# Start-up of the block: packed loading of the first three weight units, interleaved first projections, later norm statistics, and more instructions held in program order

A Trainium2 kernel in Tile, reviewed for correctness before it was run.

## The reference

~~~python
import jax, jax.numpy as jnp
from jax import lax
import numpy as np
D_MODEL = 1024
BATCH = 1
SEQ = 512
DEPTH = 1
F_WIDTH = D_MODEL
F_GROUPS = 4
F_GROUP_DIM = F_WIDTH // F_GROUPS
M_WIDTH = 2 * D_MODEL
M_HEADS = 4
M_HEAD_DIM = M_WIDTH // M_HEADS
QKV_BLOCK = 4
CONV_K = 5
CHUNK = 128
N_BRANCHES = 2
EPS = 1e-6
IN_COLS = 2 * F_WIDTH + 3 * M_WIDTH + N_BRANCHES * D_MODEL
kernel_name = "hybrid_fnet_mlstm_gated_block"
def rmsnorm(x, w):
    xf = x.astype(jnp.float32)
    y = xf * lax.rsqrt(jnp.mean(xf * xf, axis=-1, keepdims=True) + EPS)
    return (y * w.astype(jnp.float32)).astype(x.dtype)
def fourier_mix(xf):
    b, s, _ = xf.shape
    xg = xf.astype(jnp.float32).reshape(b, s, F_GROUPS, F_GROUP_DIM)
    y = jnp.fft.fft2(xg, axes=(1, 3), norm="ortho").real
    return y.reshape(b, s, F_WIDTH).astype(xf.dtype)
def block_diag_proj(x, w):
    b, s, width = x.shape
    xb = x.reshape(b, s, width // QKV_BLOCK, QKV_BLOCK)
    return jnp.einsum('bsnc,ncd->bsnd', xb, w).reshape(b, s, width)
def centred_dwconv(x, w, bias):
    y = lax.conv_general_dilated(
        x, w[:, None, :], window_strides=(1,),
        padding=[(CONV_K // 2, CONV_K // 2)],
        dimension_numbers=('NWC', 'WIO', 'NWC'),
        feature_group_count=x.shape[-1])
    return y + bias
def mlstm_chunkwise(q, k, v, i_pre, log_f):
    b, h, s, d = q.shape
    nc = s // CHUNK
    def to_chunks(t):
        t = t.reshape(b, h, nc, CHUNK, *t.shape[3:])
        return jnp.moveaxis(t, 2, 0)
    xs = (to_chunks(q), to_chunks(k), to_chunks(v), to_chunks(i_pre), to_chunks(log_f))
    lower = jnp.tril(jnp.ones((CHUNK, CHUNK), dtype=bool))
    def step(carry, inp):
        c_st, n_st, m_st = carry
        qt, kt, vt, it, ft = inp
        bcum = jnp.cumsum(ft, axis=-1)
        dmat = bcum[..., :, None] - bcum[..., None, :] + it[..., None, :]
        dmat = jnp.where(lower, dmat, -jnp.inf)
        m_t = jnp.maximum(bcum + m_st[..., None], jnp.max(dmat, axis=-1))
        s_mat = jnp.einsum('bhtd,bhsd->bhts', qt, kt) * jnp.exp(dmat - m_t[..., None])
        inter = jnp.exp(bcum + m_st[..., None] - m_t)
        num = (jnp.einsum('bhts,bhsd->bhtd', s_mat, vt)
               + inter[..., None] * jnp.einsum('bhvk,bhtk->bhtv', c_st, qt))
        den = jnp.sum(s_mat, axis=-1) + inter * jnp.einsum('bhk,bhtk->bht', n_st, qt)
        h_out = num / jnp.maximum(jnp.abs(den), jnp.exp(-m_t))[..., None]
        g = bcum[..., -1]
        w_log = g[..., None] - bcum + it
        m_new = jnp.maximum(g + m_st, jnp.max(w_log, axis=-1))
        decay = jnp.exp(g + m_st - m_new)
        ws = jnp.exp(w_log - m_new[..., None])
        c_new = decay[..., None, None] * c_st + jnp.einsum('bhs,bhsv,bhsk->bhvk', ws, vt, kt)
        n_new = decay[..., None] * n_st + jnp.einsum('bhs,bhsk->bhk', ws, kt)
        return (c_new, n_new, m_new), h_out
    init = (jnp.zeros((b, h, d, d), jnp.float32),
            jnp.zeros((b, h, d), jnp.float32),
            jnp.zeros((b, h), jnp.float32))
    _, hs = lax.scan(step, init, xs)
    return jnp.moveaxis(hs, 0, 2).reshape(b, h, s, d)
def setup_inputs(seed: int = 0) -> dict:
    key = jax.random.key(seed)
    ks = jax.random.split(key, 24)
    def nrm(k, shape, scale):
        return jax.random.normal(k, shape, jnp.float32) * scale
    gate_in = 3 * M_WIDTH
    f_bias = jnp.broadcast_to(jnp.linspace(3.0, 6.0, M_HEADS, dtype=jnp.float32), (DEPTH, M_HEADS))
    nb = M_WIDTH // QKV_BLOCK
    return {
        "x": nrm(ks[0], (BATCH, SEQ, D_MODEL), 1.0),
        "norm_w": 1.0 + nrm(ks[1], (DEPTH, D_MODEL), 0.02),
        "w_in": nrm(ks[2], (DEPTH, D_MODEL, IN_COLS), D_MODEL ** -0.5),
        "w_fourier": nrm(ks[3], (DEPTH, F_WIDTH, D_MODEL), F_WIDTH ** -0.5),
        "conv_w": nrm(ks[4], (DEPTH, CONV_K, M_WIDTH), CONV_K ** -0.5),
        "conv_b": nrm(ks[5], (DEPTH, M_WIDTH), 0.02),
        "w_q": nrm(ks[6], (DEPTH, nb, QKV_BLOCK, QKV_BLOCK), QKV_BLOCK ** -0.5),
        "w_k": nrm(ks[7], (DEPTH, nb, QKV_BLOCK, QKV_BLOCK), QKV_BLOCK ** -0.5),
        "w_v": nrm(ks[8], (DEPTH, nb, QKV_BLOCK, QKV_BLOCK), QKV_BLOCK ** -0.5),
        "w_igate_fwd": nrm(ks[9], (DEPTH, gate_in, M_HEADS), 0.1 * gate_in ** -0.5),
        "b_igate_fwd": nrm(ks[10], (DEPTH, M_HEADS), 0.1),
        "w_fgate_fwd": nrm(ks[11], (DEPTH, gate_in, M_HEADS), 0.1 * gate_in ** -0.5),
        "b_fgate_fwd": f_bias + nrm(ks[12], (DEPTH, M_HEADS), 0.01),
        "w_igate_bwd": nrm(ks[13], (DEPTH, gate_in, M_HEADS), 0.1 * gate_in ** -0.5),
        "b_igate_bwd": nrm(ks[14], (DEPTH, M_HEADS), 0.1),
        "w_fgate_bwd": nrm(ks[15], (DEPTH, gate_in, M_HEADS), 0.1 * gate_in ** -0.5),
        "b_fgate_bwd": f_bias + nrm(ks[16], (DEPTH, M_HEADS), 0.01),
        "hnorm_w": 1.0 + nrm(ks[17], (DEPTH, M_WIDTH), 0.02),
        "skip_w": 1.0 + nrm(ks[18], (DEPTH, M_WIDTH), 0.02),
        "w_mlstm": nrm(ks[19], (DEPTH, M_WIDTH, D_MODEL), M_WIDTH ** -0.5),
        "w_out": nrm(ks[20], (DEPTH, D_MODEL, D_MODEL), D_MODEL ** -0.5),
        "final_norm_w": 1.0 + nrm(ks[21], (D_MODEL,), 0.02),
    }
def reference(x, norm_w, w_in, w_fourier, conv_w, conv_b, w_q, w_k, w_v,
              w_igate_fwd, b_igate_fwd, w_fgate_fwd, b_fgate_fwd,
              w_igate_bwd, b_igate_bwd, w_fgate_bwd, b_fgate_bwd,
              hnorm_w, skip_w, w_mlstm, w_out, final_norm_w):
    bsz, seq, _ = x.shape
    split_points = np.cumsum([F_WIDTH, F_WIDTH, M_WIDTH, M_WIDTH, M_WIDTH]).tolist()
    def to_heads(t):
        return jnp.transpose(t.reshape(bsz, seq, M_HEADS, M_HEAD_DIM), (0, 2, 1, 3)).astype(jnp.float32)
    for l in range(DEPTH):
        h = rmsnorm(x, norm_w[l])
        proj = h @ w_in[l]
        x_f, z_f, x_m, z_m, o_m, g_logits = jnp.split(proj, split_points, axis=-1)
        y_a = (fourier_mix(x_f) * jax.nn.silu(z_f)) @ w_fourier[l]
        x_c = jax.nn.silu(centred_dwconv(x_m, conv_w[l], conv_b[l]))
        q = block_diag_proj(x_c, w_q[l])
        k = block_diag_proj(x_c, w_k[l])
        v = block_diag_proj(x_m, w_v[l])
        qkv = jnp.concatenate([q, k, v], axis=-1)
        i_fwd = jnp.transpose(qkv @ w_igate_fwd[l] + b_igate_fwd[l], (0, 2, 1)).astype(jnp.float32)
        f_fwd = jax.nn.log_sigmoid(jnp.transpose(qkv @ w_fgate_fwd[l] + b_fgate_fwd[l], (0, 2, 1)).astype(jnp.float32))
        i_bwd = jnp.transpose(qkv @ w_igate_bwd[l] + b_igate_bwd[l], (0, 2, 1)).astype(jnp.float32)
        f_bwd = jax.nn.log_sigmoid(jnp.transpose(qkv @ w_fgate_bwd[l] + b_fgate_bwd[l], (0, 2, 1)).astype(jnp.float32))
        qh = to_heads(q) * (M_HEAD_DIM ** -0.5)
        kh = to_heads(k)
        vh = to_heads(v)
        h_fwd = mlstm_chunkwise(qh, kh, vh, i_fwd, f_fwd)
        h_bwd = jnp.flip(mlstm_chunkwise(jnp.flip(qh, 2), jnp.flip(kh, 2), jnp.flip(vh, 2),
                                         jnp.flip(i_bwd, 2), jnp.flip(f_bwd, 2)), 2)
        h_cell = jnp.transpose(h_fwd + h_bwd, (0, 2, 1, 3))
        h_cell = h_cell * jax.nn.sigmoid(o_m.astype(jnp.float32)).reshape(bsz, seq, M_HEADS, M_HEAD_DIM)
        h_cell = h_cell * lax.rsqrt(jnp.mean(h_cell * h_cell, axis=-1, keepdims=True) + EPS)
        h_cell = h_cell.reshape(bsz, seq, M_WIDTH).astype(x.dtype) * hnorm_w[l]
        y_b = ((h_cell + skip_w[l] * x_c) * jax.nn.silu(z_m)) @ w_mlstm[l]
        g_a, g_b = jnp.split(jax.nn.sigmoid(g_logits), N_BRANCHES, axis=-1)
        x = x + (g_a * y_a + g_b * y_b) @ w_out[l]
    return rmsnorm(x, final_norm_w)
_drawn_inputs = setup_inputs
def setup_inputs(seed=0):
    import zlib
    import numpy as np
    out = dict(_drawn_inputs(seed))
    spreads = {}
    factors = {'norm_w': 3.095,
     'conv_b': 3.349,
     'w_igate_fwd': 3.915,
     'b_igate_fwd': 64.0,
     'w_fgate_fwd': 8.0,
     'w_igate_bwd': 3.878,
     'b_igate_bwd': 26.019,
     'w_fgate_bwd': 8.0,
     'hnorm_w': 53.285,
     'skip_w': 25.273,
     'final_norm_w': 7.58}
    for name, (base, spread) in spreads.items():
        noise = np.random.default_rng([zlib.crc32(name.encode()), seed]).standard_normal(out[name].shape)
        drawn = base * np.exp(spread * noise) if base else spread * noise
        out[name] = __import__('jax').numpy.asarray(drawn.astype(out[name].dtype))
    for name, factor in factors.items():
        out[name] = (out[name] * factor).astype(out[name].dtype)
    return out
~~~

## The kernel before

This version passed the check below.

Parts that the change does not touch are left out, as marked.

~~~python
import math
from contextlib import ExitStack
import concourse.bass as bass
import concourse.tile as tile
from concourse import mybir
from concourse._compat import with_exitstack
F32 = mybir.dt.float32
F32R = mybir.dt.float32r
AF = mybir.ActivationFunctionType
ALU = mybir.AluOpType
AX = mybir.AxisListType
S = 512
D = 1024
P = 128
NH = 4
EPS = 1e-6
NRAW = 3
NG = 16
NB = 5
JOBS = (10, 13, 16, 22, 26, 29, 34, 37, 42, 45, 51, 56, 60)
NWARM = 13
XO = (4, 5, 6, 7, 8, 9, 10, 11, 12, 13, 14, 15, 0, 1, 2, 3)
NU0 = 3
SSQ_AT, RB_AT = (2, 2), (2, 6)
LOAD_AT, FOLD_AT, CONV_AT, DRAIN_AT = 5, 8, 4, 12
Z_FIRST = 3
LOW = ("ones", "mhalf", "warm", "vecs", "raw", "whi", "wlo", "consts", "rb", "rc", "rr", "ss", "fss", "gb")
HIGH = ("sz0", "sz1", "so0", "so1", "t2k")
V_NW, V_CB, V_CW, V_HN, V_SK = 0, 8, 24, 104, 120
V_WQ, V_WV, V_WK, V_WKR, V_END = 136, 200, 264, 328, 584
C_ID, C_MASK, C_BSEL, C_SEL, C_END = 0, 128, 160, 168, 296
F_CC, F_ST, F_ROW, F_END = 0, 514, 1026, 1155
@with_exitstack
def hybrid_block(ctx: ExitStack, tc, xT, xn, units, blocks, vecs, gates, gbias, consts, dft, fnw, out):
    nc = tc.nc
    te, ve, se, gp = nc.tensor, nc.vector, nc.scalar, nc.gpsimd
    pools = {}
    def open_pool(key, side):
        guard = tc.tile_pool(name=f"pool_{key}", bufs=1, side=side, reuse_waits="tile")
        pools[key] = (guard, guard.__enter__())
    def close_pool(key):
        pools.pop(key)[0].__exit__(None, None, None)
    open_pool("low", "left")
    open_pool("work", "left")
    open_pool("edge", "right")
    pools["edge"][1].tile([P, 24], F32, tag="edge", name="edge", bufs=1)
    open_pool("high", "right")
    open_pool("wide", "right")
    ps = ctx.enter_context(tc.tile_pool(name="ps", bufs=4, space=bass.MemoryType.PSUM))
    dram = ctx.enter_context(tc.tile_pool(name="sums", bufs=1, space=bass.MemoryType.DRAM))
    count = [0]
    def tl(tag, shape, dtype=F32, bufs=1, pool=None, shift=0):
        count[0] += 1
        if pool is None:
            pool = "wide" if tag[:2] in ("sa", "sb") else "gw" if tag in ("gwh", "gwl") else "low" if tag in LOW else "high" if tag in HIGH else "work"
        n = math.prod(shape[1:])
        t = pools[pool][1].tile([shape[0], -(-(n + shift) // 64) * 64], dtype, tag=tag, name=f"{tag}_{count[0]}", bufs=bufs)
# ... lines 58 to 60 left out
        names = "abcd"[: len(shape) - 1]
        return t.rearrange(f"p ({' '.join(names)}) -> p {' '.join(names)}", **dict(zip(names, shape[1:])))
    def bank(tag, cols=512, rows=P):
        count[0] += 1
        return ps.tile([rows, cols], F32, tag=tag, name=f"{tag}_{count[0]}", bufs=4)
    def t2k(dtype=F32, cols=S):
        return tl("t2k", [P, cols], dtype, bufs=3)
    def hi_of(dst, src, scale=1.0):
        se.activation(dst, src, AF.Copy, scale=scale)
    def lo_of(dst, src, hi):
        ve.tensor_tensor(out=dst, in0=src, in1=hi.bitcast(F32), op=ALU.subtract)
    def pin(ins, on=True):
        return tc.keep_in_program_order(ins) if on else ins
    def mm3(acc, wh, wl, xh, xl, start, stop, pinned=False, group=True):
        skip = {} if group else {"skip_group_check": True}
        pin(te.matmul(acc, wh, xh, start=start, stop=False, **skip), pinned)
        te.matmul(acc, wh, xl, start=False, stop=False, **skip)
        te.matmul(acc, wl, xh, start=False, stop=stop, **skip)
    sums = {(b, k): dram.tile([P, 4 * S], F32, tag=f"sum{b}{k}", name=f"sum{b}{k}") for b in range(NB) for k in range(4)}
    def blk(n, name):
        cs = slice((n % 4) * S, (n % 4 + 1) * S)
        if name[0] == "s":
            return sums[n // 4, int(name[1]) - 1][:, cs]
        return blocks[n // 4, {"a11": 0, "a12": 1, "a21": 2, "a22": 3}[name]][:, cs]
    seq = []
    for n in range(NG):
        seq += [(n, "a11"), (n - 1, "s3"), (n, "s1"), (n, "a12"), (n, "s2"), (n - 1, "a22"), (n, "s4")]
    seq = [blk(n, name) for n, name in seq if n >= 0]
    plan = [[units[i]] for i in range(64)] + [seq[i : i + 2] for i in range(0, len(seq), 2)]
    first_pair, last_pair = 64, len(plan)
    plan += [[blk(NG - 1, "s3")], [units[64]], [blk(NG - 1, "a22")]] + [[units[i]] for i in range(65, 72)]
    for name in ("a11", "s1", "a12", "s2", "s4", "s3", "a22"):
        src = sums[4, int(name[1]) - 1] if name[0] == "s" else blocks[4, {"a11": 0, "a12": 1, "a22": 3}[name]]
        plan += [[src[:, 1024 * n : 1024 * n + 1024]] for n in range(2)]
    nplan = len(plan)
    raws, items = {}, []
    state = {"raw": 0, "split": 0, "job": 0, "at": 0}
    def fetch():
        i = state["raw"]
        if i < nplan:
            raws[i] = tl("raw", [P, 1024], bufs=NRAW)
            if len(plan[i]) == 1:
                w = plan[i][0].shape[1]
                pin(nc.sync.dma_start(raws[i][:, 0:w], plan[i][0]))
            else:
                for n, src in enumerate(plan[i]):
                    pin(nc.sync.dma_start(raws[i][:, n * S : (n + 1) * S], src))
            state["raw"] += 1
    def raw_unit(i):
        while state["raw"] <= i:
            fetch()
        return raws.pop(i)
    def prepare():
        i = state["split"]
        r = raw_unit(i)
        extra = i >= first_pair and i % 4 >= 2
        hi = tl("gwh" if extra else "whi", [P, 1024], F32R, bufs=2)
        lo = tl("gwl" if extra else "wlo", [P, 1024], F32R, bufs=2)
        w = 1024 if len(plan[i]) == 2 else plan[i][0].shape[1]
        hi_of(hi[:, 0:w], r[:, 0:w])
        lo_of(lo[:, 0:w], r[:, 0:w], hi[:, 0:w])
        items.append((hi, lo))
        state["split"] += 1
        fetch()
    def sum_job(i):
        if i < 4 * NB:
            pin(nc.sync.dma_start(sums[i // 4, i % 4], blocks[i // 4, (2, 0, 0, 1)[i % 4]], max_dma_last_dim=4 * S * 4))
        if i > 0:
            b, k = (i - 1) // 4, (i - 1) % 4
            src = (blocks[b, 3], sums[b, 0], blocks[b, 2], sums[b, 1])[k]
            pin(gp.dma_start(sums[b, k], src, accum_op=ALU.add, max_dma_last_dim=4 * S * 4))
    def next_job():
        if state["job"] <= 4 * NB:
            sum_job(state["job"])
            state["job"] += 1
    def unit():
        i = state["split"]
        if state["at"] < len(JOBS) and i >= JOBS[state["at"]]:
            state["at"] += 1
            next_job()
        while len(items) < (4 if "gw" in pools else 2) and state["split"] < nplan:
            prepare()
        return items.pop(0)
    ones = tl("ones", [P, P])
    gp.memset(ones, 1.0)
    mhalf = tl("mhalf", [P, 1])
    gp.memset(mhalf, -0.5)
    warm = tl("warm", [P, 1])
    se.activation(warm, mhalf, AF.Silu)
    junk = bank("wk")
    for n in range(NWARM):
        te.matmul(junk[:, 0:P], ones, ones, start=True, stop=True)
    vc = tl("vecs", [P, V_WKR])
    def col(o):
        return vc[:, o : o + 1]
    xt = [tl(f"{('vhi', 'vlo')[k // 4]}{k % 4}", [P, S]) for k in range(8)]
    nc.sync.dma_start(vc[:, 0:8], vecs[:, 0:8])
    x_hi = [tl(f"hhi{k}", [P, 2, S], F32R) for k in range(4)]
    x_lo = [tl(f"hlo{k}", [P, 2, S], F32R) for k in range(4)]
    def hv(t, k):
        return t[k // 2][:, k % 2, :]
    def load_x(k):
        nc.sync.dma_start(xt[k], xT[k])
        hi_of(hv(x_hi, k), xt[k], scale=col(V_NW + k))
        ve.scalar_tensor_tensor(out=hv(x_lo, k), in0=xt[k], scalar=col(V_NW + k), in1=hv(x_hi, k).bitcast(F32),
                                op0=ALU.mult, op1=ALU.subtract)
    def load_part(i, n):
        if n == 0:
            raws[i] = tl("raw", [P, 1024], bufs=NRAW)
            if i < 2:
                items.append((tl("whi", [P, 1024], F32R, bufs=2), tl("wlo", [P, 1024], F32R, bufs=2)))
            else:
                items.append((tl("so0", [P, 1024], F32R), tl("so1", [P, 1024], F32R)))
        hs = slice(n * 256, (n + 1) * 256)
        nc.sync.dma_start(raws[i][:, hs], units[i][:, hs])
        hi_of(items[i][0][:, hs], raws[i][:, hs])
        lo_of(items[i][1][:, hs], raws[i][:, hs], items[i][0][:, hs])
    state["raw"] = state["split"] = NU0
    for k in range(8):
        load_x(k)
        if k % 2 == 0:
            for i in range(NU0):
                load_part(i, k // 2)
    for i in range(NU0):
        raws.pop(i)
    ident_c = tl("consts", [P, C_END])
    wkr = tl("a_col", [P, 16, 4, 4])
    nc.sync.dma_start(ident_c[:, 0:C_MASK], consts[:, 0:C_MASK])
    fetch()
    nc.sync.dma_start(vc[:, 8:V_WKR], vecs[:, 8:V_WKR])
    fetch()
    nc.sync.dma_start(wkr, vecs[:, V_WKR:V_END].rearrange("p (i c d) -> p i c d", i=16, c=4))
    nc.sync.dma_start(ident_c[:, C_MASK:C_END], consts[:, C_MASK:C_END])
    ident = ident_c[:, C_ID : C_ID + P]
    mask = ident_c[:, C_MASK : C_MASK + 32]
    def wview(name):
        return vc[:, name : name + 64].rearrange("p (i d) -> p i d", i=16)
    sqs = []
    for g in range(2):
        part = []
        for k in range(4):
            sq = tl(f"{('sa', 'sb')[g]}{k}", [P, S])
            se.activation(sq, xt[4 * g + k], AF.Square)
            part.append(sq)
        for k in range(1, 4):
            ve.tensor_tensor(out=part[0], in0=part[0], in1=part[k], op=ALU.add)
        sqs.append(part[0])
    w_gate = [tl(f"wf{j}", [P, 16, 32]) for j in range(2)]
    for j in range(2):
        gp.memset(w_gate[j], 0.0)
    m4 = tl("m4", [P, 16, 4])
    prod = tl("em_r", [P, 16, 4, 4])
    ve.tensor_tensor(out=prod, in0=wkr, in1=wview(V_WQ).unsqueeze(2).to_broadcast([P, 16, 4, 4]), op=ALU.mult)
    ve.tensor_reduce(out=m4, in_=prod, axis=AX.X, op=ALU.add)
    ve.tensor_scalar(out=m4, in0=m4, scalar1=float(512.0 ** -0.5), scalar2=None, op0=ALU.mult)
    grep, folded = {}, []
    def load_gates():
        for n, t in enumerate(("vhi0", "vlo0", "vhi1", "vlo1", "vhi2", "vlo2")):
            j, half = n // 2, n % 2
            grep[j, half] = tl(t, [P, 8, 16, 4])
            src = gates[:, j, 8 * half : 8 * half + 8].rearrange("p i (g d) -> p i g d", d=4)
            pin(nc.sync.dma_start(grep[j, half], src))
    folds = []
    def fold_gates(n):
        if n == 0:
            folds.extend([tl("vhi3", [P, 2, 16, 16]), tl("vlo3", [P, 1, 16, 16])])
        j, half = n // 2, n % 2
        hs = slice(8 * half, 8 * half + 8)
        g = grep[j, half]
        w = wview((V_WQ, V_WK, V_WV)[j])[:, hs].unsqueeze(2).to_broadcast([P, 8, 16, 4])
        pin(ve.tensor_tensor(out=g, in0=g, in1=w, op=ALU.mult))
        ve.tensor_reduce(out=folds[j // 2][:, j % 2, hs, :], in_=g, axis=AX.X, op=ALU.add)
        if n == 5:
            folded.append(True)
            f = folds[0]
            ve.tensor_tensor(out=w_gate[0][:, :, 0:16], in0=f[:, 0], in1=f[:, 1], op=ALU.add)
            se.activation(w_gate[1][:, :, 0:16], folds[1][:, 0], AF.Copy)
    gate_ps = bank("wk")
    pending = []
    xm, xc = {}, {}
    def gate_mm(items):
        for a in range(0, len(items), 2):
            for b in range(2):
                p, i = items[a + b]
                for j, r in enumerate((xc[i], xm[i])):
                    rows = slice(32 * (2 * b + j), 32 * (2 * b + j) + 32)
                    te.matmul(gate_ps[rows, :], w_gate[j][:, i, :], r, start=p < 2, stop=p >= 14,
                              tile_position=(0, 32 * (2 * b + j)))
    rb = tl("rb", [P, S])
    rc = tl("rc", [P, 4])
    def norm_rows():
        ssq = bank("wk", cols=4)
        for b in range(4):
            for g in range(2):
                te.matmul(ssq[:, b : b + 1], sqs[g][:, b * P : (b + 1) * P], ones[:, 0:1], start=g == 0, stop=g == 1)
        ve.tensor_scalar(out=rc, in0=ssq, scalar1=1.0 / D, scalar2=EPS, op0=ALU.mult, op1=ALU.add)
        gp.tensor_tensor(out=rc, in0=rc, in1=mhalf[:, 0:1].to_broadcast([P, 4]), op=ALU.pow)
    def norm_bcast():
        diag = tl("sa15", [P, 4, P])
        for b in range(4):
            se.activation(diag[:, b], ident, AF.Copy, scale=rc[:, b : b + 1])
        rbp = bank("wk")
        te.matmul(rbp, ones, diag.rearrange("p b c -> p (b c)"), start=True, stop=True)
        se.activation(rb, rbp, AF.Copy)
    kept = []
    def conv(i):
        p = len(xc)
        src = xm[i]
        cv = t2k()
        cw = [col(V_CW + 5 * i + k) for k in range(5)]
        se.activation(cv, src, AF.Identity, scale=cw[2], bias=col(V_CB + i))
        for k, o, s in ((0, slice(2, 512), slice(0, 510)), (1, slice(1, 512), slice(0, 511)),
                        (3, slice(0, 511), slice(1, 512)), (4, slice(0, 510), slice(2, 512))):
            ve.scalar_tensor_tensor(out=cv[:, o], in0=src[:, s], scalar=cw[k], in1=cv[:, o], op0=ALU.mult, op1=ALU.add)
        xc[i] = tl(f"sb{i}", [P, S])
        se.activation(xc[i], cv, AF.Silu)
        if p >= 12:
            xch, xcl = (tl(f"{t}{i}", [P, S], F32R) for t in ("phi", "plo"))
            hi_of(xch, xc[i])
            lo_of(xcl, xc[i], xch)
            kept.append((xch, xcl))
        pending.append((p, i))
    def proj(hooks={}):
        wh, wl = unit()
        acc = bank("acc")
        for k in range(8):
            if k in hooks:
                hooks[k]()
            ks = slice(k * P, (k + 1) * P)
            mm3(acc, wh[:, ks], wl[:, ks], hv(x_hi, k), hv(x_lo, k), k == 0, k == 7, k in hooks)
        return acc
    def evac(dst, acc, func=None):
        ve.tensor_tensor(out=dst, in0=acc, in1=rb, op=ALU.mult)
        if func:
            se.activation(dst, dst, func)
    sz = []
    def new_sz():
        z2 = [tl(f"sz{n}", [P, 2, S]) for n in range(2)]
        sz.extend(z2[n // 2][:, n % 2, :] for n in range(4))
    def z_unit(d):
        if not sz:
            new_sz()
        evac(sz[d], proj(), AF.Silu)
    ready, waiting = [], []
    for n, (kind, i) in enumerate([("z", 0)] + [("x", i) for i in XO]):
        hooks = {}
        for (at, k), fn in ((SSQ_AT, norm_rows), (RB_AT, norm_bcast)):
            if at == n:
                hooks[k] = fn
        acc = proj(hooks)
        if kind == "z":
            new_sz()
            waiting.append((None, sz[i], acc, AF.Silu))
        else:
            xm[i] = tl(f"sa{i}", [P, S])
            waiting.append((i, xm[i], acc, None))
        if n >= RB_AT[0]:
            for j, *args in waiting:
                evac(*args)
                if j is not None:
                    ready.append(j)
            waiting.clear()
        if n == LOAD_AT:
            load_gates()
        if n >= CONV_AT and ready:
            conv(ready.pop(0))
        while n >= DRAIN_AT and ready:
            conv(ready.pop(0))
        if FOLD_AT <= n < FOLD_AT + 6:
            fold_gates(n - FOLD_AT)
        if folded and len(pending) >= 5:
            gate_mm([pending.pop(0) for _ in range(4)])
    for d in range(1, Z_FIRST):
        z_unit(d)
# ... lines 335 to 337 left out
    mx_r = tl("mx_r", [P, S], F32R)
    bsel = tl("bsel", [P, 8], F32R)
    def gate_chain():
        gb = tl("gb", [64, 2])
        pin(nc.sync.dma_start(gb, gbias))
        graw = t2k()
        se.activation(graw, gate_ps, AF.Copy)
        spare = [tl(t, [64, 2, S]) for t in ("so0", "so1")]
        s0, s1, s2, s3 = spare[0][:, 0, :], spare[0][:, 1, :], spare[1][:, 0, :], spare[1][:, 1, :]
        s4, s5 = tl("wf2", [64, S]), tl("wf3", [64, S])
        ig, z, e, u, w = s0, s1, s2, s3, s4
        for j, t in enumerate((ig, z)):
            sp = bank("acc", rows=64)
            te.matmul(sp, ident_c[:, C_SEL + 64 * j : C_SEL + 64 * j + 64], graw, start=True, stop=True)
            se.activation(t[0:32, :], sp[0:32, :], AF.Identity, bias=gb[0:32, j : j + 1])
            se.activation(t[32:64, ::-1], sp[32:64, :], AF.Identity, bias=gb[32:64, j : j + 1])
# ... lines 354 to 356 left out
        ve.scalar_tensor_tensor(out=w, in0=u, scalar=-1.0, in1=e, op0=ALU.add, op1=ALU.subtract)
        se.activation(u, u, AF.Ln)
        ve.scalar_tensor_tensor(out=w, in0=z, scalar=0.0, in1=w, op0=ALU.min, op1=ALU.add)
        ve.tensor_tensor(out=w, in0=w, in1=u, op=ALU.subtract)
        fc = e
        ve.tensor_tensor_scan(out=fc, data0=ones[0:64, 0:1].to_broadcast([64, S]), data1=w, initial=0.0,
                              op0=ALU.mult, op1=ALU.add)
        a, mx = u, z
        ve.tensor_tensor(out=a, in0=ig, in1=fc, op=ALU.subtract)
        ve.tensor_tensor_scan(out=mx, data0=a, data1=a, initial=0.0, op0=ALU.max, op1=ALU.max)
        ve.tensor_tensor(out=fc, in0=fc, in1=mx, op=ALU.add)
        an, mxn, mn = s5, s0, s4
        for dst, srct in ((an, a), (mxn, mx), (mn, fc)):
            ve.tensor_copy(dst[0:32, :], srct[0:32, :])
            ve.tensor_copy(dst[32:64, ::-1], srct[32:64, :])
        for dst, srct in ((mx_r, mxn), (em_r, mn)):
            se.activation(dst[0:64, :], srct, AF.Copy)
            ve.tensor_tensor(out=dst[64:128, :], in0=srct, in1=dst[0:64, :].bitcast(F32), op=ALU.subtract)
        se.activation(bsel, ident_c[:, C_BSEL : C_BSEL + 8], AF.Copy)
        return an
    def gate_cols(an):
        tp = bank("acc", cols=256)
        for b in range(4):
            te.transpose(tp[:, b * 64 : (b + 1) * 64], an[:, b * P : (b + 1) * P], ident[0:64, 0:64])
        ve.tensor_copy(a_col.rearrange("p b r -> p (b r)"), tp)
    half = tl("half", [P, 2, 2])
    gp.memset(half, 0.0)
    for dr in range(2):
        gp.memset(half[:, dr, dr : dr + 1], 1.0)
    half_r = tl("half_r", [P, 2, P], F32R)
    se.activation(half_r.rearrange("p r (j m) -> p r j m", j=2), half.unsqueeze(3).to_broadcast([P, 2, 2, 64]), AF.Copy)
    u_hi, u_lo = {}, {}
    for h in range(NH):
        c0 = 4 * h
        mb = tl("t2k", [P, 4, 32, 4], bufs=3)
        mh = tl("mhi", [P, 4, P], F32R)
        ml = tl("mlo", [P, 4, P], F32R)
        mk = mask.unsqueeze(1).unsqueeze(3).to_broadcast([P, 4, 32, 4])
        ve.tensor_tensor(out=mb, in0=m4[:, c0 : c0 + 4, :].unsqueeze(2).to_broadcast([P, 4, 32, 4]), in1=mk, op=ALU.mult)
        mbf = mb.rearrange("p i n c -> p i (n c)")
        hi_of(mh, mbf)
        lo_of(ml, mbf, mh)
        xh, xl, qh, ql = [], [], [], []
        for d in range(4):
            if h == 0:
                xh.append(kept[d][0])
                xl.append(kept[d][1])
                continue
            a_, b_ = tl(f"phi{d}", [P, S], F32R), tl(f"plo{d}", [P, S], F32R)
            hi_of(a_, xc[c0 + d])
            lo_of(b_, xc[c0 + d], a_)
            xh.append(a_)
            xl.append(b_)
        for d in range(4):
            acc = bank("wk")
            mm3(acc, mh[:, d, :], ml[:, d, :], xh[d], xl[d], True, True)
            a_, b_ = tl(f"vhi{d}", [P, S], F32R), tl(f"vlo{d}", [P, S], F32R)
            hi_of(a_, acc)
            lo_of(b_, acc, a_)
            qh.append(a_)
            ql.append(b_)
        next_job()
        if h == 0:
# ... lines 420 to 423 left out
        def decay():
            ws = [tl(f"wf{b}", [P, 640]) for b in range(4)]
            for dr in range(2):
                bc = bank("acc")
                te.matmul(bc, bsel[:, 4 * dr + h : 4 * dr + h + 1].to_broadcast([P, P]), mx_r, start=True, stop=True)
                for b in range(4):
                    n = (b + 1) * P
                    o, s = (slice(n, 640), slice(b * P, S)) if dr == 0 else (slice(0, n), slice(0, n))
                    r = 32 * dr + h
                    se.activation(ws[b][:, o], bc[:, s], AF.Exp, scale=-1.0, bias=a_col[:, b, r : r + 1])
# ... lines 434 to 445 left out
        for b in range(4):
            sp = bank("wk")
            bs = slice(b * P, (b + 1) * P)
            for d in range(4):
                mm3(sp, xh[d][:, bs], xl[d][:, bs], qh[d], ql[d], d == 0, d == 3)
            sps.append(sp)
        next_job()
        if h > 0:
            sz.clear()
        else:
            for d in range(Z_FIRST, 4):
                z_unit(d)
            gate_cols(rows)
            ws = decay()
        ops = [bank("acc") for _ in range(4)]
        def o_unit(n):
            wh, wl = unit()
            for k2 in range(2):
                k = 2 * n + k2
                for t in range(4):
                    ts = slice(t * P, (t + 1) * P)
                    ks = slice(k2 * S, (k2 + 1) * S)
                    te.matmul(ops[t], hv(x_hi, k)[:, ts], wh[:, ks], start=k == 0, stop=False)
                    te.matmul(ops[t], hv(x_hi, k)[:, ts], wl[:, ks], start=False, stop=False)
                    te.matmul(ops[t], hv(x_lo, k)[:, ts], wh[:, ks], start=False, stop=k == 7)
        o_unit(0)
        so2 = [tl(f"so{n}", [P, 2, S]) for n in range(2)]
# ... lines 473 to 480 left out
        sf, sb_ = t2k(), t2k()
        for acc, first, rest, off in ((sf, 0, (1, 2, 3), P), (sb_, 3, (2, 1, 0), 0)):
            for b in rest:
                n = (b + 1) * P
                rng = slice(n - P, S) if off else slice(0, n)
                wr = slice(n, 640) if off else slice(0, n)
                if b == rest[0]:
                    full = slice(P, 640) if off else slice(0, S)
                    keep = slice(0, P) if off else slice(n, S)
                    keepw = slice(P, 2 * P) if off else slice(n, S)
                    ve.tensor_copy(acc[:, keep], ws[first][:, keepw])
                    fr = slice(2 * P, 640) if off else slice(0, n)
                    ve.tensor_tensor(out=acc[:, rng], in0=ws[first][:, fr], in1=ws[b][:, wr], op=ALU.add)
# ... lines 494 to 618 left out
    def block():
# ... lines 620 to 622 left out
        return held.pop(0)
    def product(acc, xh, xl, n, first):
        wh, wl = block()
        for k in range(4):
# ... lines 627 to 641 left out
    def group(out0, out1, func=None, then=None):
        X = bank("acc")[:, 0:256]
# ... lines 644 to 648 left out
        Z = bank("wk")[:, 0:256]
        product(Z, t_hi, t_lo, 0, True)
        se.activation(p5, Z, AF.Copy)
        Y = bank("wk")[:, 0:256]
# ... lines 653 to 787 left out
    t0s = {}
    def m_split(key, src):
        shape = [src.shape[0]] + list(src.shape[1:])
        hi, lo = (tl(f"m{key[0]}{x}{key[1]}", shape, F32R, pool="last") for x in "hl")
# ... lines 792 to 795 left out
    for j in range(8):
# ... lines 797 to 815 left out
        else:
            k = j - 4
            hi, lo = m_split(("c", k), ga)
            for n in range(2):
                mb[1 + n, k] = hi[:, 256 * n : 256 * n + 256], lo[:, 256 * n : 256 * n + 256]
            ts = tl("ms", [P, 3, 256], pool="last", bufs=2)
            b12, b21, b22 = gates_a[k][:, 256:512], ga[:, 0:256], ga[:, 256:512]
            ve.scalar_tensor_tensor(out=ts[:, 0], in0=t0s[k], scalar=-1.0, in1=b22, op0=ALU.mult, op1=ALU.subtract)
# ... lines 824 to 829 left out
    for n, (t, half) in enumerate([(0, 0), (1, 0), (2, 1), (3, 1), (2, 0), (3, 0), (0, 1), (1, 1)]):
        res[t, half] = tl(f"yb{n}", [P, S], pool="yb")
        nc.sync.dma_start(res[t, half], xn[t * P : (t + 1) * P, half * S : (half + 1) * S])
    rows = {}
    def part(t, half, cs):
        y = res[t, half][:, cs]
        sq = t2k()[:, 0 : cs.stop - cs.start]
        ss = tl("fss", [P, 1], bufs=4)
        se.activation(sq, y, AF.Square, scale=1.0 / 32.0, accum_out=ss)
        if t not in rows:
            rows[t] = tl("rr", [P, 1], bufs=4)
            gp.tensor_scalar(out=rows[t], in0=ss, scalar1=EPS, scalar2=None, op0=ALU.add)
        else:
            gp.tensor_tensor(out=rows[t], in0=rows[t], in1=ss, op=ALU.add)
        if t == 1 or half == 0:
            ve.tensor_tensor(out=y, in0=y, in1=fn[:, half * S + cs.start : half * S + cs.stop], op=ALU.mult)
    def finish(t):
        r = rows[t]
        gp.tensor_tensor(out=r, in0=r, in1=mhalf, op=ALU.pow)
        for half in range(2):
            y = res[t, half]
            if half == 0:
                se.activation(y, y, AF.Copy, scale=r)
            elif t == 1:
                ve.tensor_scalar(out=y, in0=y, scalar1=r, scalar2=None, op0=ALU.mult)
            else:
                ve.scalar_tensor_tensor(out=y, in0=y, scalar=r, in1=fn[:, half * S : (half + 1) * S], op0=ALU.mult, op1=ALU.mult)
            nc.sync.dma_start(out[t * P : (t + 1) * P, half * S : (half + 1) * S], y)
    full = slice(0, S)
    def wide_product(accs, ms, first, pieces, then):
        ws = [unit() for _ in range(2)]
        for t in range(2):
            ts = slice(t * P, (t + 1) * P)
            for cs in pieces[t]:
                for k in range(4):
                    wh, wl = (v[:, k % 2 * S + cs.start : k % 2 * S + cs.stop] for v in ws[k // 2])
                    h_, l_ = (v[:, ts] for v in ms[k])
                    acc = accs[t, cs.start][:, cs]
                    start, stop = first and k == 0, k == 3
                    te.matmul(acc, h_, wh, start=start, stop=False, skip_group_check=True)
                    te.matmul(acc, h_, wl, start=False, stop=False, skip_group_check=True)
                    te.matmul(acc, l_, wh, start=False, stop=stop, skip_group_check=True)
                then(t, cs)
    def add(accs, t0, half, op, last):
        def then(t, cs):
            y = res[t0 + t, half][:, cs]
            ve.tensor_tensor(out=y, in0=y, in1=accs[t, cs.start][:, cs], op=op)
            if last:
                part(t0 + t, half, cs)
# ... lines 879 to 882 left out
    def banks(tag):
        return {(t, 0): bank(tag) for t in range(2)}
    def both(one, two):
        def then(t, cs):
# ... lines 887 to 891 left out
    X, Z, Y = banks("acc"), banks("wk"), banks("acc")
# ... lines 893 to 898 left out
    W = {(0, 0): bank("wk"), (1, 0): bank("acc"), (1, 256): bank("acc")}
    wide_product(W, blk4(mt, 3), True, [[full], [slice(0, 256), slice(256, S)]], add(W, 0, 1, ALU.subtract, True))
    for key in ("last", "yb", "low", "five", "four", "gw", "high", "edge"):
        close_pool(key)
def _layouts(inputs):
    import numpy as np
    w_in = np.asarray(inputs["w_in"])[0]
    def cols(c0, n=128, perm=None):
        idx = np.arange(c0, c0 + n) if perm is None else perm
        return w_in[:, idx].reshape(8, 128, n).transpose(1, 0, 2).reshape(128, 8 * n)
    def moving(w, c0):
        return [w[2 * i * 128 : (2 * i + 2) * 128, c0 : c0 + 512].reshape(2, 128, 512).transpose(1, 0, 2).reshape(128, 1024)
                for i in range(4)]
    fperm = []
    for g in range(4):
        fperm.append(256 * g + np.arange(128))
        fperm.append(256 * g + np.concatenate([[128], np.arange(255, 128, -1)]))
    us = [cols(4096)] + [cols(2048 + 128 * i) for i in XO]
    for h in range(4):
        z = [cols(4096 + 512 * h + 128 * d) for d in range(4)]
        o = moving(w_in, 6144 + 512 * h)
        us += z[1:] + o if h == 0 else o + z
    wm = np.asarray(inputs["w_mlstm"])[0].reshape(16, 128, 8, 128).transpose(0, 2, 1, 3)
    for q in range(2):
        for n in range(8):
            jc = [(n, k) if n < 4 else (2 * (n % 2) + k // 4, 4 * (n // 2) + k % 4) for k in range(8)]
            us.append(np.concatenate([wm[c, 4 * q + j] for j, c in jc], axis=1))
    pairs = [cols(9216 + 128 * j) for j in range(8)]
    pairs += [cols(128 * j) for j in range(8)]
    pairs += [cols(0, perm=1024 + fperm[j]) for j in (0, 2, 4, 6, 1, 3, 5, 7)]
    pairs += [cols(8192 + 128 * j) for j in range(8)]
    blocks = np.stack(pairs).reshape(4, 4, 2, 128, 2, 512).transpose(0, 2, 4, 3, 1, 5).reshape(4, 4, 128, 2048)
    wf = np.asarray(inputs["w_fourier"])[0][np.concatenate(fperm)]
    us += [wf[:, 128 * j : 128 * j + 128].reshape(8, 128, 128).transpose(1, 0, 2).reshape(128, 1024) for j in range(8)]
    wo = np.asarray(inputs["w_out"])[0]
    last = wo.reshape(2, 4, 128, 2, 512).transpose(3, 0, 2, 1, 4).reshape(1, 4, 128, 2048)
    blocks = np.concatenate([blocks, last])
    units = np.stack(us)
    x = np.asarray(inputs["x"])[0]
    xT = x.T.reshape(8, 128, 512)
    def per_ch(v):
        return np.asarray(v).reshape(-1, 128).T
    def blk(w):
        return np.asarray(w)[0].reshape(16, 128, 4).transpose(1, 0, 2).reshape(128, 64)
    cw = np.asarray(inputs["conv_w"])[0].T.reshape(16, 128, 5).transpose(1, 0, 2).reshape(128, 80)
    wkr = np.repeat(np.asarray(inputs["w_k"])[0].reshape(512, 16), 4, axis=0).reshape(16, 128, 16).transpose(1, 0, 2).reshape(128, 256)
    vecs = np.concatenate([per_ch(inputs["norm_w"][0]), per_ch(inputs["conv_b"][0]), cw, per_ch(inputs["hnorm_w"][0]),
                           per_ch(inputs["skip_w"][0]), blk(inputs["w_q"]), blk(inputs["w_v"]), blk(inputs["w_k"]), wkr], axis=1)
    gw = np.concatenate([np.asarray(inputs[n])[0] for n in ("w_igate_fwd", "w_igate_bwd", "w_fgate_fwd", "w_fgate_bwd")], axis=1)
    gates = np.stack([np.repeat(gw[2048 * j : 2048 * j + 2048].reshape(512, 4, 16).transpose(0, 2, 1).reshape(512, 64), 4, axis=0).reshape(16, 128, 64).transpose(1, 0, 2)
                      for j in range(3)], axis=1)
    gbias = np.zeros((64, 2), np.float32)
    for j, n in enumerate("if"):
        gbias[0:4, j] = np.asarray(inputs[f"b_{n}gate_fwd"])[0]
        gbias[32:36, j] = np.asarray(inputs[f"b_{n}gate_bwd"])[0]
    consts = np.zeros((128, C_END), np.float32)
    consts[:, C_ID : C_ID + 128] = np.eye(128)
    consts[np.arange(128), C_MASK + np.arange(128) // 4] = 1.0
    for dr in range(2):
        for h in range(4):
            consts[32 * dr + h, C_BSEL + 4 * dr + h] = 1.0
            consts[64 + 32 * dr + h, C_BSEL + 4 * dr + h] = 1.0
            for j in range(2):
                for part in range(4):
                    consts[32 * part + 8 * j + 4 * dr + h, C_SEL + 64 * j + 32 * dr + h] = 1.0
    sc = 1.0 / np.sqrt(512.0 * 256.0)
    c = np.arange(256)[:, None]
    k = np.arange(129)[None, :]
    cc = np.concatenate([np.cos(2 * np.pi * (c * k % 256) / 256), np.sin(2 * np.pi * (c * k[:, :128] % 256) / 256)], axis=1)
    p0 = np.arange(128)[:, None]
    pos = [np.cos(2 * np.pi * (p0 * np.arange(0, 257, 2) % 512) / 512), np.cos(2 * np.pi * (p0 * np.arange(1, 256, 2) % 512) / 512),
           np.sin(2 * np.pi * (p0 * np.arange(2, 255, 2) % 512) / 512),
           np.sin(2 * np.pi * ((p0 + 1) * np.arange(1, 256, 2) % 512) / 512)]
    row = np.zeros((128, 129))
    row[0] = np.where(np.arange(129) % 2 == 0, 1.0, -1.0)
    dft = np.concatenate([cc.reshape(2, 128, 257).transpose(1, 0, 2).reshape(128, 514)] + [sc * m for m in pos] + [sc * row],
                         axis=1).astype(np.float32)
    fnw = np.broadcast_to(np.asarray(inputs["final_norm_w"])[None, :], (128, 1024))
    return [("xT", xT), ("xn", x), ("units", units), ("blocks", blocks), ("vecs", vecs), ("gates", gates), ("gbias", gbias),
            ("consts", consts), ("dft", dft), ("fnw", fnw)]
def kernel(**inputs):
    import numpy as np
    import concourse.bacc as bacc
    from concourse.bass_utils import run_bass_kernel_spmd
    nc = bacc.Bacc("TRN2", target_bir_lowering=False, num_devices=1, dynamic_dma_scratch_size=1024)
    arrays, args = {}, []
    for name, a in _layouts(inputs):
        a = np.ascontiguousarray(a)
        arrays[f"in_{name}_dram"] = a
        args.append(nc.dram_tensor(f"in_{name}_dram", a.shape, mybir.dt.from_np(a.dtype), kind="ExternalInput").ap())
    args.append(nc.dram_tensor("out_0_dram", (S, D), F32, kind="ExternalOutput").ap())
    with tile.TileContext(nc, schedule_with_timeline_sim=True) as tc:
        hybrid_block(tc, *args)
    r = run_bass_kernel_spmd(nc, [arrays], core_ids=[0])
    return r.results[0]["out_0_dram"].reshape(1, S, D)
~~~

## The change

The change aims to shorten the start of the kernel. The host packs the first three weight units into `first`, so that one DMA brings a quarter of all three; the first packet and the norm weights are issued from the ScalarE queue while x arrives through SyncE. The three projections then run interleaved over pairs of k in `first_units`, so TensorE can begin on the first two x tiles. Unit 3 is prepared early, the sum-of-squares work moves behind these projections, and several ScalarE and TensorE instructions are pinned so that the scheduler does not pull them ahead of urgent work.

~~~diff
--- before.py
+++ after.py
@@ -20,9 +20,9 @@
 JOBS = (10, 13, 16, 22, 26, 29, 34, 37, 42, 45, 51, 56, 60)
 NWARM = 13
 XO = (4, 5, 6, 7, 8, 9, 10, 11, 12, 13, 14, 15, 0, 1, 2, 3)
 NU0 = 3
-SSQ_AT, RB_AT = (2, 2), (2, 6)
+SSQ_AT, RB_AT = (3, 4), (4, 0)
 LOAD_AT, FOLD_AT, CONV_AT, DRAIN_AT = 5, 8, 4, 12
 Z_FIRST = 3
 LOW = ("ones", "mhalf", "warm", "vecs", "raw", "whi", "wlo", "consts", "rb", "rc", "rr", "ss", "fss", "gb")
 HIGH = ("sz0", "sz1", "so0", "so1", "t2k")
@@ -30,9 +30,9 @@
 V_WQ, V_WV, V_WK, V_WKR, V_END = 136, 200, 264, 328, 584
 C_ID, C_MASK, C_BSEL, C_SEL, C_END = 0, 128, 160, 168, 296
 F_CC, F_ST, F_ROW, F_END = 0, 514, 1026, 1155
 @with_exitstack
-def hybrid_block(ctx: ExitStack, tc, xT, xn, units, blocks, vecs, gates, gbias, consts, dft, fnw, out):
+def hybrid_block(ctx: ExitStack, tc, xT, xn, first, units, blocks, vecs, gates, gbias, consts, dft, fnw, out):
     nc = tc.nc
     te, ve, se, gp = nc.tensor, nc.vector, nc.scalar, nc.gpsimd
     pools = {}
     def open_pool(key, side):
@@ -144,50 +144,49 @@
     ones = tl("ones", [P, P])
     gp.memset(ones, 1.0)
     mhalf = tl("mhalf", [P, 1])
     gp.memset(mhalf, -0.5)
+    xt = [tl(f"{('vhi', 'vlo')[k // 4]}{k % 4}", [P, S]) for k in range(8)]
+    vc = tl("vecs", [P, V_WKR])
+    starts = [tl("raw", [P, 1024], bufs=NRAW)]
+    nc.scalar.dma_start(starts[0][:, 0:768], first[0])
+    nc.scalar.dma_start(vc[:, 0:8], vecs[:, 0:8])
+    nc.sync.dma_start(xt[0], xT[0])
     warm = tl("warm", [P, 1])
-    se.activation(warm, mhalf, AF.Silu)
+    pin(se.activation(warm, mhalf, AF.Silu))
     junk = bank("wk")
     for n in range(NWARM):
         te.matmul(junk[:, 0:P], ones, ones, start=True, stop=True)
-    vc = tl("vecs", [P, V_WKR])
     def col(o):
         return vc[:, o : o + 1]
-    xt = [tl(f"{('vhi', 'vlo')[k // 4]}{k % 4}", [P, S]) for k in range(8)]
-    nc.sync.dma_start(vc[:, 0:8], vecs[:, 0:8])
     x_hi = [tl(f"hhi{k}", [P, 2, S], F32R) for k in range(4)]
     x_lo = [tl(f"hlo{k}", [P, 2, S], F32R) for k in range(4)]
     def hv(t, k):
         return t[k // 2][:, k % 2, :]
-    def load_x(k):
-        nc.sync.dma_start(xt[k], xT[k])
+    def split_x(k):
         hi_of(hv(x_hi, k), xt[k], scale=col(V_NW + k))
         ve.scalar_tensor_tensor(out=hv(x_lo, k), in0=xt[k], scalar=col(V_NW + k), in1=hv(x_hi, k).bitcast(F32),
                                 op0=ALU.mult, op1=ALU.subtract)
-    def load_part(i, n):
-        if n == 0:
-            raws[i] = tl("raw", [P, 1024], bufs=NRAW)
-            if i < 2:
-                items.append((tl("whi", [P, 1024], F32R, bufs=2), tl("wlo", [P, 1024], F32R, bufs=2)))
-            else:
-                items.append((tl("so0", [P, 1024], F32R), tl("so1", [P, 1024], F32R)))
-        hs = slice(n * 256, (n + 1) * 256)
-        nc.sync.dma_start(raws[i][:, hs], units[i][:, hs])
-        hi_of(items[i][0][:, hs], raws[i][:, hs])
-        lo_of(items[i][1][:, hs], raws[i][:, hs], items[i][0][:, hs])
+    firsts = []
     state["raw"] = state["split"] = NU0
-    for k in range(8):
-        load_x(k)
-        if k % 2 == 0:
-            for i in range(NU0):
-                load_part(i, k // 2)
-    for i in range(NU0):
-        raws.pop(i)
+    for names in (("whi", "wlo"), ("whi", "wlo"), ("so0", "so1")):
+        firsts.append([tl(t, [P, 1024], F32R, bufs=2 if t[0] == "w" else 1) for t in names])
+    for n in range(4):
+        if n > 0:
+            starts.append(tl("raw", [P, 1024], bufs=NRAW) if n < 3 else tl("rawx", [P, 768]))
+            nc.sync.dma_start(xt[2 * n], xT[2 * n])
+            nc.sync.dma_start(starts[n][:, 0:768], first[n])
+        nc.sync.dma_start(xt[2 * n + 1], xT[2 * n + 1])
+        split_x(2 * n)
+        for i in range(NU0):
+            src, dst = slice(256 * i, 256 * i + 256), slice(256 * n, 256 * n + 256)
+            hi_of(firsts[i][0][:, dst], starts[n][:, src])
+            lo_of(firsts[i][1][:, dst], starts[n][:, src], firsts[i][0][:, dst])
+        split_x(2 * n + 1)
     ident_c = tl("consts", [P, C_END])
     wkr = tl("a_col", [P, 16, 4, 4])
     nc.sync.dma_start(ident_c[:, 0:C_MASK], consts[:, 0:C_MASK])
-    fetch()
+    prepare()
     nc.sync.dma_start(vc[:, 8:V_WKR], vecs[:, 8:V_WKR])
     fetch()
     nc.sync.dma_start(wkr, vecs[:, V_WKR:V_END].rearrange("p (i c d) -> p i c d", i=16, c=4))
     nc.sync.dma_start(ident_c[:, C_MASK:C_END], consts[:, C_MASK:C_END])
@@ -199,9 +198,9 @@
     for g in range(2):
         part = []
         for k in range(4):
             sq = tl(f"{('sa', 'sb')[g]}{k}", [P, S])
-            se.activation(sq, xt[4 * g + k], AF.Square)
+            pin(se.activation(sq, xt[4 * g + k], AF.Square))
             part.append(sq)
         for k in range(1, 4):
             ve.tensor_tensor(out=part[0], in0=part[0], in1=part[k], op=ALU.add)
         sqs.append(part[0])
@@ -251,17 +250,17 @@
     def norm_rows():
         ssq = bank("wk", cols=4)
         for b in range(4):
             for g in range(2):
-                te.matmul(ssq[:, b : b + 1], sqs[g][:, b * P : (b + 1) * P], ones[:, 0:1], start=g == 0, stop=g == 1)
+                pin(te.matmul(ssq[:, b : b + 1], sqs[g][:, b * P : (b + 1) * P], ones[:, 0:1], start=g == 0, stop=g == 1))
         ve.tensor_scalar(out=rc, in0=ssq, scalar1=1.0 / D, scalar2=EPS, op0=ALU.mult, op1=ALU.add)
         gp.tensor_tensor(out=rc, in0=rc, in1=mhalf[:, 0:1].to_broadcast([P, 4]), op=ALU.pow)
     def norm_bcast():
         diag = tl("sa15", [P, 4, P])
         for b in range(4):
             se.activation(diag[:, b], ident, AF.Copy, scale=rc[:, b : b + 1])
         rbp = bank("wk")
-        te.matmul(rbp, ones, diag.rearrange("p b c -> p (b c)"), start=True, stop=True)
+        pin(te.matmul(rbp, ones, diag.rearrange("p b c -> p (b c)"), start=True, stop=True))
         se.activation(rb, rbp, AF.Copy)
     kept = []
     def conv(i):
         p = len(xc)
@@ -279,8 +278,16 @@
             hi_of(xch, xc[i])
             lo_of(xcl, xc[i], xch)
             kept.append((xch, xcl))
         pending.append((p, i))
+    def first_units():
+        accs = [bank(t) for t in ("acc", "wk", "acc")]
+        for n in range(4):
+            for (wh, wl), acc in zip(firsts, accs):
+                for k in (2 * n, 2 * n + 1):
+                    ks = slice(k * P, (k + 1) * P)
+                    mm3(acc, wh[:, ks], wl[:, ks], hv(x_hi, k), hv(x_lo, k), k == 0, k == 7)
+        return accs
     def proj(hooks={}):
         wh, wl = unit()
         acc = bank("acc")
         for k in range(8):
@@ -301,14 +308,15 @@
         if not sz:
             new_sz()
         evac(sz[d], proj(), AF.Silu)
     ready, waiting = [], []
+    early = first_units()
     for n, (kind, i) in enumerate([("z", 0)] + [("x", i) for i in XO]):
         hooks = {}
         for (at, k), fn in ((SSQ_AT, norm_rows), (RB_AT, norm_bcast)):
             if at == n:
                 hooks[k] = fn
-        acc = proj(hooks)
+        acc = early[n] if n < NU0 else proj(hooks)
         if kind == "z":
             new_sz()
             waiting.append((None, sz[i], acc, AF.Silu))
         else:
@@ -371,9 +379,9 @@
             ve.tensor_copy(dst[32:64, ::-1], srct[32:64, :])
         for dst, srct in ((mx_r, mxn), (em_r, mn)):
             se.activation(dst[0:64, :], srct, AF.Copy)
             ve.tensor_tensor(out=dst[64:128, :], in0=srct, in1=dst[0:64, :].bitcast(F32), op=ALU.subtract)
-        se.activation(bsel, ident_c[:, C_BSEL : C_BSEL + 8], AF.Copy)
+        pin(se.activation(bsel, ident_c[:, C_BSEL : C_BSEL + 8], AF.Copy))
         return an
     def gate_cols(an):
         tp = bank("acc", cols=256)
         for b in range(4):
@@ -933,8 +941,9 @@
     wo = np.asarray(inputs["w_out"])[0]
     last = wo.reshape(2, 4, 128, 2, 512).transpose(3, 0, 2, 1, 4).reshape(1, 4, 128, 2048)
     blocks = np.concatenate([blocks, last])
     units = np.stack(us)
+    first = units[0:3].reshape(3, 128, 4, 256).transpose(2, 1, 0, 3).reshape(4, 128, 768)
     x = np.asarray(inputs["x"])[0]
     xT = x.T.reshape(8, 128, 512)
     def per_ch(v):
         return np.asarray(v).reshape(-1, 128).T
@@ -973,9 +982,9 @@
     row[0] = np.where(np.arange(129) % 2 == 0, 1.0, -1.0)
     dft = np.concatenate([cc.reshape(2, 128, 257).transpose(1, 0, 2).reshape(128, 514)] + [sc * m for m in pos] + [sc * row],
                          axis=1).astype(np.float32)
     fnw = np.broadcast_to(np.asarray(inputs["final_norm_w"])[None, :], (128, 1024))
-    return [("xT", xT), ("xn", x), ("units", units), ("blocks", blocks), ("vecs", vecs), ("gates", gates), ("gbias", gbias),
+    return [("xT", xT), ("xn", x), ("first", first), ("units", units), ("blocks", blocks), ("vecs", vecs), ("gates", gates), ("gbias", gbias),
             ("consts", consts), ("dft", dft), ("fnw", fnw)]
 def kernel(**inputs):
     import numpy as np
     import concourse.bacc as bacc
~~~

## The check

The check is the build for the chip, then a run in the instruction-level simulator with its race detector on. The run must end, and the outputs must be finite and agree with the reference within bounds. The ways it can end:

A. it passes
B. a data race: two accesses to the same memory (SBUF, PSUM or DRAM) that nothing orders, a PSUM bank conflict among them
C. a semaphore race: a wait that different increments can meet, or an increment or clear that is not ordered with a wait and can change what the wait sees
D. deadlock or hang: instructions wait on each other for ever, whether the build finds the cycle, the simulator stops, or the run times out
E. NaN or inf turns up in an output or on the way
F. wrong values: finite, but they differ from the reference by more than the check allows
G. a read of memory that was never written or still holds another tile's data, or an access out of bounds
H. the build refuses the kernel: no space, an operand or instruction that the hardware rules do not allow, or a check of the builder such as low-precision accumulation
I. the chip stops the program with an error

## The review, before the run

**Host layout.** `units[0:3].reshape(3, 128, 4, 256).transpose(2, 1, 0, 3).reshape(4, 128, 768)` gives `[n, p, 256*i + c]` = unit i, column 256n + c. The kernel reads `src = 256*i` and writes `dst = 256*n`, so the two agree. The argument list and the list from `_layouts` both have `first` between `xn` and `units`. The name `first` is rebound later by `for acc, first, rest, off in ...`, but its four DMAs are traced long before that. Safe.

**x tiles.** `xt[0]` is loaded up front, `xt[2n]` for n = 1..3 and `xt[2n+1]` for n = 0..3, so all eight are loaded. Each `split_x` follows its load, and `vc[:, 0:8]` is loaded before any use. Safe.

**raw slots (3).** `starts[0..2]` take three slots and `starts[3]` has its own tag, `rawx`. Only columns 0:768 are written and only those are read. The `prepare()` call fetches unit 3, splits it and fetches unit 4; the following `fetch()` takes unit 5. These need `starts[0]`, `[1]` and `[2]` released, and their only readers are the early splits. Afterwards `state["raw"]` is 6 and `split` is 4. The old code had the same values after the `unit()` calls of trips 0 to 2.

**whi/wlo slots (2).** `firsts[0]` and `firsts[1]` fill both. The split of unit 3 therefore waits until `first_units` has finished with `firsts[0]`, although those matmuls are traced later. The pinned Squares stand behind that split on ScalarE, which is the place to look for a cycle. `first_units` needs only x splits and first-unit splits, all traced before `prepare()`. It needs neither Squares nor `rb`. The chain is splits, `first_units`, unit 3 split, Squares, `ssq`, which has no cycle. `so0`/`so1` are next written in `gate_chain`.

**Unit numbering.** At n = 3, `items` holds unit 3; `unit()` prepares unit 4 and pops unit 3, which is `XO[2]`, the channel block of trip 3. `JOBS` sees `split` = 4, as before.

**PSUM.** `acc` has four banks: `early[0]`, `early[2]`, trip 3 and trip 4. Evacuation starts at n = 4, after `norm_bcast` has been issued at k = 0 of that trip, so no fifth `acc` bank is needed before `rb` exists. `wk` holds `junk`, `early[1]`, `ssq` and `rbp`, which is four; `gate_ps` is first written later and can take the bank of `junk`. Each interleaved group has its own bank, so by the Trainium skill's PSUM page one group's start flag cannot clear another's bits. Each starts at k = 0 and stops at k = 7.

**Pins on TensorE.** `ssq` waits on Squares and VectorE adds; `rbp` waits on `diag`, `rc` and `ssq`. None of these needs a later matmul. The pinned `bsel` copy waits only on earlier ScalarE work and on the DMA that loads `ident_c`, and unit splits prepared ahead there need slots whose matmuls are already traced.

**Downstream state.** At n = 4 `ready` holds `XO[0..3]` in both versions, so `conv`, `fold_gates` and `gate_mm` keep their trips. `sa15` is still the scratch for `diag`; `sa0..3` and `sb0..3` still hold the squares before `xm` and `xc` take those tags.

**Numerics.** Each accumulator still adds k = 0..7 in the same order with the same hi/lo products. The values should be unchanged.

**Races.** The two ScalarE-queue DMAs write tiles whose readers are tracked. The reuse of `starts[0]` by unit 3 waits on those readers, and they waited on the DMA.

**Least trusted place.** `rawx` adds 3072 bytes per partition to `work`, and nothing is removed. The visible tags come to roughly 38 KB low, 22.5 KB high, 65.5 KB wide and 87 KB work, about 213 KB against about 228 KB (224 KiB less the 1 KiB scratch). That leaves room, but the omitted lines may hold further tags, and later pools (`gw`, `four`, `five`) may be open beside `work`. `sz0` was free at that moment, so choosing a new tag suggests there is slack. The second doubt is the pinned Squares behind a slot wait; the trace above closes it.

Chances: A 0.73, B 0.03, C 0.02, D 0.08, E 0.01, F 0.02, G 0.02, H 0.08, I 0.01.

Forecast: A

## The result

The version passed the check. It also gave the right result on a Trainium2 chip.

## Which parts matter

Each of these was run through the same check:

- the change without its part at lines 255 to 263 (from `te.matmul(ssq[:, b : b + 1], sqs[g][:, b * P : (b + 1) * P], ones[:, 0`) of the kernel before: passed the check

## Why

The riskiest place is the third use of the two `whi`/`wlo` slots. `firsts[0]` and `firsts[1]` fill them. The early `prepare()` writes a third tile of each tag, so its split must wait for `firsts[0]` to be released.

In code order the waiter, that split, stands first. The holder's last readers, the matmuls of `first_units`, stand later. This holds because those matmuls read only `hv(x_hi, k)`, `hv(x_lo, k)` and the pieces of `firsts`. All are written in the `for n in range(4)` loop, ahead of `prepare()`. The Squares and VectorE adds traced after `prepare()` feed only `norm_rows`, which `first_units` does not need. Had `prepare()` stood before the last pass's splits, the waiter could have stood ahead of work its own release needs, unless the scheduler reordered it (not run).

The second place is PSUM. Until `rb` exists nothing in `waiting` can be evacuated. With `RB_AT` at (4, 0), the `acc` banks in use are `early[0]`, `early[2]`, trip 3 and trip 4: four, and the tag has `bufs=4`. Trip 5 needs a fifth, but the evacuations at `n >= RB_AT[0]` stand before it.

Had the hook been at trip 5, k = 4, the first matmul of trip 5 would wait for `early[0]`'s bank. That bank is freed by an evacuation that needs `rb`, whose matmul stands later in TensorE's code order (not run).

The `wk` tag counts the same way: `junk`, `early[1]`, `ssq` and `rbp` fill four. `gate_ps` is first written later and can take the bank of `junk`, which no printed instruction reads.

The interleaved accumulation is sound because `accs = [bank(t) for t in ("acc", "wk", "acc")]` gives each group its own bank. According to the Trainium skill's page "PSUM — Partial Sum Buffer", a group's first matmul clears the written bits over a whole bank in the quadrants it writes. Putting two of these groups in one bank would let one group's start discard the other's partial sum, and the chip would raise no error.

The values hold because the packed layout and its reader agree. The host stores unit i, column 256n + c at `first[n, p, 256*i + c]`. The kernel splits columns `slice(256 * i, 256 * i + 256)` of packet n into columns `slice(256 * n, 256 * n + 256)` of unit i. Those columns are the weight slices for k = 2n and 2n + 1, the only ones that pass n of `first_units` reads. Swapping `src` and `dst` would leave columns 768 to 1024 of the `firsts` tiles unwritten, though `first_units` reads them, and at n = 3 would address past the 768 columns of `rawx` (not run).

Unit numbering stays in step. `acc = early[n] if n < NU0 else proj(hooks)` skips three `unit()` calls, and `state["split"]` starts at 3. Trip 3 therefore pops unit 3. After trip 2 both versions have `split` = 4, `raw` = 6 and one entry in `items`.

Columns 768 to 1024 of the `starts` tiles in `raw` are never written and never read. The extra tag `rawx` fits, since the build accepted it.

The pins on `ssq` and `rbp` are not needed to pass the check: without that part of the change it still passed. By the name `keep_in_program_order` they affect placement; the runs do not show their effect. The other pins, the ScalarE DMA queue and `prepare()` were not run separately. The runs do not show how far the kernel is from a slot or space limit, nor whether the start became faster.

## On a chip

This version also gave the right result on a Trainium2 chip. For changes like this, every reader has to wait for the full completion of its own DMA: the skill's DMA page says completion is not first-in-first-out per issuing engine, and loads now come from both ScalarE and SyncE. How many chip runs were made, and their timing, is not shown.

## The review in hindsight

The forecast was right. Two steps decided it: the chain "splits, `first_units`, unit 3 split, Squares, `ssq`, which has no cycle", and the count of four `acc` banks before `rb` exists. Both rest on printed lines and hold.

Two steps were weaker than they sounded. "The pinned Squares stand behind that split on ScalarE" assumes what the pin does; its exact meaning is not shown. The conclusion survives either reading, because `first_units` never reads the Squares, and that is the stronger argument. The space estimate counted the visible tags roughly, but for the omitted lines it leaned on "choosing a new tag suggests there is slack", which infers room from the author's choice. The build settled it.

The pins on TensorE were rightly judged harmless. The run without that part shows they are also unnecessary for passing the check.

## What to carry to other kernels

When preparation of a later tile is moved ahead of the work that frees its slot, list what that freeing work needs and check that all of it stands before the waiter in code order. When an evacuation depends on a value computed later, count the PSUM banks held up to that point against the tag's `bufs`. Interleaved accumulation groups that write the same quadrants and each use a start flag should each have their own bank, since one group's start flag clears written bits across a whole bank in the quadrants it writes.
